# A change to a kernel

A Trainium2 kernel in Tile for eight cores. Each change is traced through the code before it is run; then its result is given, and at the end why.

## The inputs

From the reference program:

~~~python
D_MODEL = 1024
BATCH = 1
SEQ = 256
DEPTH = 2
HEAD_DIM = 64
ATTN_HEADS = 8
ATTN_WIDTH = ATTN_HEADS * HEAD_DIM
GLA_HEADS = 4
GLA_DK = 64
GLA_DV = 128
GLA_K_WIDTH = GLA_HEADS * GLA_DK
GLA_V_WIDTH = GLA_HEADS * GLA_DV
GLA_GATE_RANK = 16
GLA_TAU = 16.0
GLA_CHUNK = 64
MIX_WIDTH = ATTN_WIDTH + GLA_V_WIDTH
IN_WIDTH = 3 * ATTN_WIDTH + 2 * GLA_K_WIDTH + 2 * GLA_V_WIDTH + GLA_GATE_RANK
D_FF = -(-8 * D_MODEL // (3 * 256)) * 256
ROPE_THETA = 500000.0
ROPE_DIM = HEAD_DIM // 4
DILATED_PATTERNS = ((128, 1), (512, 4), (2048, 16))
N_PATTERNS = len(DILATED_PATTERNS)
N_KEYS = DILATED_PATTERNS[0][0] // DILATED_PATTERNS[0][1] + 1
Q_BLOCK = 128
RMS_EPS = 1e-6
kernel_name = "hymba_dilated_gla_hybrid"
F32 = jnp.float32
_drawn_inputs = setup_float32
def setup_float32(seed: int = 0) -> dict:
    key = jax.random.key(0)
    ks = jax.random.split(key, 16)
    L, D = DEPTH, D_MODEL
    def nrm(k, shape, fan_in):
        return jax.random.normal(k, shape, F32) * (fan_in ** -0.5)
    def gain(k, shape):
        return 1.0 + 0.05 * jax.random.normal(k, shape, F32)
    return {
        "x": jax.random.normal(ks[0], (BATCH, SEQ, D), F32),
        "mix_pre_norm": gain(ks[1], (L, D)),
        "mix_post_norm": gain(ks[2], (L, D)),
        "ffn_pre_norm": gain(ks[3], (L, D)),
        "ffn_post_norm": gain(ks[4], (L, D)),
        "w_in": nrm(ks[5], (L, D, IN_WIDTH), D),
        "gla_w_gate_up": nrm(ks[6], (L, GLA_GATE_RANK, GLA_K_WIDTH), GLA_GATE_RANK),
        "gla_b_gate": 0.1 * jax.random.normal(ks[7], (L, GLA_K_WIDTH), F32),
        "gla_out_norm": gain(ks[8], (L, GLA_V_WIDTH)),
        "attn_out_norm": gain(ks[9], (L, ATTN_WIDTH)),
        "w_out": nrm(ks[10], (L, MIX_WIDTH, D), MIX_WIDTH),
        "w_gate": nrm(ks[11], (L, D, D_FF), D),
        "w_up": nrm(ks[12], (L, D, D_FF), D),
        "w_down": nrm(ks[13], (L, D_FF, D), D_FF),
    }
def setup_float32(seed=0):
    import zlib
    import numpy as np
    out = dict(_drawn_inputs(seed))
    spreads = {}
    factors = {}
    for name, (base, spread) in spreads.items():
        noise = np.random.default_rng([zlib.crc32(name.encode()), seed]).standard_normal(out[name].shape)
        drawn = base * np.exp(spread * noise) if base else spread * noise
        out[name] = __import__('jax').numpy.asarray(drawn.astype(out[name].dtype))
    for name, factor in factors.items():
        out[name] = (out[name] * factor).astype(out[name].dtype)
    return out
def setup_inputs():
    return {k: jnp.asarray(v).astype(jnp.bfloat16) for k, v in setup_float32(0).items()}
~~~

## The kernel

This version passes the check below.

~~~python
import numpy as np
import ml_dtypes
import concourse.bass as bass
from concourse import mybir
A = mybir.ActivationFunctionType
O = mybir.AluOpType
BF = mybir.dt.bfloat16
F32 = mybir.dt.float32
CORES = ("core_a", "core_b", "hbm")
PAIRS = ("core_a", "core_b")
EPS = 1e-6
GROUPS = [list(range(8))]
def input_shard_spec():
    return {
        "x": (None, CORES, None),
        "gla_w_gate_up": (None, None, PAIRS),
        "gla_b_gate": (None, PAIRS),
        "w_gate": (None, None, CORES),
        "w_up": (None, None, CORES),
        "w_down": (None, CORES, None),
    }
def _decay_patterns():
    u = np.arange(128)[:, None]
    t = np.arange(128)[None, :]
    def level(half):
        mid = (t // (2 * half)) * 2 * half + half - 1
        return np.where(t > mid, (u > mid) & (u <= t), (u > t) & (u <= mid)) / 16.0
    ref = (t // 8) * 8 + 3
    base = (((u > ref) & (u <= t)).astype(float) - ((u > t) & (u <= ref))) / 16.0
    early, late = (u > t) / 16.0, (u <= t) / 16.0
    return np.concatenate(
        [base, early, level(8), -base, late, level(16), level(64), level(32), level(16)], axis=1
    )
def _block_masks():
    s = np.arange(128)[:, None]
    t = np.arange(128)[None, :]
    eight = (s // 16 == t // 16) & (s % 16 < 8) & (t % 16 >= 8)
    base = (s // 8 == t // 8) & (s <= t)
    return np.concatenate([eight, base], axis=1).astype(float)
def _rope():
    inv = 500000.0 ** (-(np.arange(8) * 2.0) / 16.0)
    ang = np.arange(256)[None, :] * inv[:, None]
    cos, sin = np.ones((64, 256)), np.zeros((64, 256))
    cos[0:8] = cos[8:16] = np.cos(ang)
    sin[0:8], sin[8:16] = np.sin(ang), -np.sin(ang)
    return np.concatenate([np.concatenate([cos / 8, cos]), np.concatenate([sin / 8, sin])], axis=1)
def _attn_mask():
    q = np.arange(256)[:, None]
    k = np.arange(256)[None, :]
    d = q - k
    mult = ((d >= 0) & (d <= 128)).astype(int) + ((d >= 0) & (d % 4 == 0)) + ((d >= 0) & (d % 16 == 0))
    m = np.where(mult > 0, np.log(np.maximum(mult, 1)), -30000.0)
    m = np.concatenate([m[0:128, 0:128], m[128:256, :]], axis=1)
    high = m.astype(ml_dtypes.bfloat16).astype(np.float64)
    return np.concatenate([high, m - high], axis=1)
def _square_consts():
    swap = np.zeros((128, 128))
    for base in (0, 64):
        for i in range(8):
            swap[base + i + 8, base + i] = 1
            swap[base + i, base + i + 8] = 1
    ones_h = np.zeros((128, 128))
    ones_h[0:64, 0:64] = 1.0 / 128
    ones_h[64:128, 64:128] = 1.0 / 512
    return np.concatenate([swap, ones_h], axis=1)
def kernel(tc, ins, outs):
    nc = tc.nc
    E = mybir.EngineType
    with tc.sbuf_pool(name="const", bufs=1) as cp, tc.sbuf_pool(name="wts", bufs=1) as wp, \
            tc.sbuf_pool(name="work", bufs=2) as sp, tc.sbuf_pool(name="once", bufs=1) as op, \
            tc.psum_pool(name="psum", bufs=7) as pp, \
            tc.psum_pool(name="pmain", bufs=1) as pm, \
            tc.manual_schedule(engines={E.PE, E.Activation, E.DVE}):
        _body(tc, ins, outs[0], cp, wp, sp, op, pp, pm)
def _body(tc, ins, out, cp, wp, sp, op, pp, pm):
    nc = tc.nc
    V, S, T, G = nc.vector, nc.scalar, nc.tensor, nc.gpsimd
    sync = mybir.DependencyInfo(mybir.DependencyClass.Sync, mybir.DependencyReason.DATA)
    LNEXP, SILU = "natural_log_exp_and_others", "silu_and_others"
    act = S.activation
    bf = lambda a: np.ascontiguousarray(a).astype(ml_dtypes.bfloat16)
    d_sq = nc.inline_tensor(bf(_square_consts()), name="c_sq")
    d_dec = nc.inline_tensor(bf(_decay_patterns()), name="c_dec")
    d_msk = nc.inline_tensor(bf(_block_masks()), name="c_msk")
    d_rope = nc.inline_tensor(bf(_rope()), name="c_rope")
    d_att = nc.inline_tensor(bf(_attn_mask()), name="c_att")
    def ps(cols=512, name="ps", dt=F32):
        return pp.tile([128, cols], dt, name=name, tag="ps")
    x_rows = cp.tile([32, 1024], BF, name="x_rows")
    nc.sync.dma_start(out=x_rows[:], in_=ins["x"][0, :, :])
    pid = nc.sync.partition_id()
    grow = [cp.tile([16, 128], BF, name="grow0"), cp.tile([64, 128], BF, name="grow1")]
    norm_rows = lambda n: ins[n].rearrange("l (k p) -> (l k) p", p=128)
    S.dma_start(out=grow[0][:], in_=norm_rows("mix_pre_norm"))
    S.preload_act_table_set(LNEXP)
    sq_c = cp.tile([128, 256], BF, name="sq_c")
    S.dma_start(out=sq_c[:], in_=d_sq[:])
    rope = cp.tile([128, 2, 256], BF, name="rope")
    att = cp.tile([128, 2, 384], BF, name="att")
    S.dma_start(out=rope[:], in_=d_rope[:].rearrange("p (a t) -> p a t", a=2))
    swap, ones_h = (sq_c[:, 128 * i:128 * i + 128] for i in range(2))
    ident = cp.tile([128, 128], BF, name="ident")
    G.memset(ident[:], 1.0)
    G.affine_select(ident[:], ident[:], [[1, 128]], O.is_equal, 0.0, base=0, channel_multiplier=-1)
    ident = ident[:]
    pick = cp.tile([64, 2, 16, 32], BF, name="pick")
    id4 = cp.tile([32, 4, 32], BF, name="id4")
    same_token = cp.tile([128, 128], BF, name="same_token")
    ones = cp.tile([128, 128], BF, name="ones")
    G.memset(ones[:], 1.0)
    G.tensor_copy(id4[:], ident[0:32, 0:32].unsqueeze(1).to_broadcast([32, 4, 32]))
    for j in range(2):
        G.tensor_copy(pick[:, j], ident[0:64, j:32:2].unsqueeze(2).to_broadcast([64, 16, 32]))
    dec = cp.tile([128, 1152], BF, name="dec")
    msk = cp.tile([128, 2, 128], BF, name="msk")
    w_in, w_g, w_u, w_d, w_o, w_gu = [], [], [], [], [], []
    def dma(after, **kw):
        i = nc.sync.dma_start(**kw)
        if after is not None:
            tc.add_manual_dep(i.ins, after.ins.name, sync, reason="paced load")
    def load_w_in(l, after):
        w = wp.tile([128, 8, 8, 64], BF, name=f"w_in{l}")
        src = ins["w_in"][l].rearrange("(k p) c -> p k c", p=128)
        gu = cp.tile([81, 64], BF, name=f"w_gu{l}")
        own = pid * 64
        pair = (pid // 2) * 64
        dma(after, out=w[:, :, 5, 0:16], in_=src[:, :, 3072:3088])
        dma(after, out=w[:, :, 4, :], in_=src[:, :, bass.ds(own + 2560, 64)])
        w_in.append(w[:].rearrange("p k a c -> p k (a c)"))
        w_gu.append(gu)
        cols = {0: own, 1: own + 512, 6: pair + 1536, 7: pair + 1792, 2: own + 1024, 3: own + 2048}
        def rest(after, which):
            for c in which:
                dma(after, out=w[:, :, c, :], in_=src[:, :, bass.ds(cols[c], 64)])
                if c == 0:
                    dma(after, out=gu[64:80, :], in_=ins["gla_w_gate_up"][l])
                    dma(after, out=gu[80:81, :], in_=ins["gla_b_gate"][l:l + 1, :])
        return rest
    def load_w_out(l, after, pieces, rows=slice(0, 4)):
        if 0 in pieces:
            w_o.append(wp.tile([128, 8, 1024], BF, name=f"w_out{l}"))
        for i in pieces:
            half, base = ((0, 512), (1, 0))[i % 2]
            lo, hi = 4 * (i // 2) + rows.start, 4 * (i // 2) + rows.stop
            dma(after, out=w_o[l][64 * half:64 * half + 64, lo:hi, :],
                in_=ins["w_out"][l, base + 64 * lo:base + 64 * hi, :].rearrange("(r p) d -> p r d", p=64))
    def load_ffn_in(l, after, names, chunks=slice(0, 8)):
        for name in names:
            to = {"w_gate": w_g, "w_up": w_u}[name]
            if chunks.start == 0:
                to.append(wp.tile([128, 8, 352], BF, name=f"{name}{l}"))
            dma(after, out=to[l][:, chunks, :], in_=ins[name][l].rearrange("(k p) c -> p k c", p=128)[:, chunks, :])
    def load_ffn_down(l, after):
        wd = wp.tile([128, 3, 1024], BF, name=f"w_d{l}")
        dma(after, out=wd[:, 0:2, :], in_=ins["w_down"][l, 0:256, :].rearrange("(f p) d -> p f d", p=128))
        dma(after, out=wd[0:96, 2, :], in_=ins["w_down"][l, 256:352, :])
        w_d.append(wd)
    rest_w_in = load_w_in(0, None)
    xt = cp.tile([128, 256], BF, name="xt")
    gains_t = [cp.tile([128, 2, 256], BF, name=f"gains_t{l}") for l in range(2)]
    def load_constants(after):
        rest_w_in(after, (0, 1))
        rest_w_in(after, (6, 7))
        dma(after, out=dec[:], in_=d_dec[:])
        dma(after, out=att[:], in_=d_att[:].rearrange("p (a t) -> p a t", a=2))
        rest_w_in(after, (2, 3))
        dma(after, out=msk[:], in_=d_msk[:].rearrange("p (a t) -> p a t", a=2))
    warm = cp.tile([128, 640], BF, name="warm")
    V.memset(warm[:], 0.0)
    ones_d = cp.tile([128, 128], BF, name="ones_d")
    V.memset(ones_d[:], 1.0 / 1024)
    ones_d = ones_d[:]
    eps = cp.tile([128, 1], F32, name="eps")
    V.memset(eps[:], EPS)
    gscale = cp.tile([128, 1], F32, name="gscale")
    V.memset(gscale[0:64], 0.125)
    V.memset(gscale[64:128], 1.0)
    glow = cp.tile([96, 256], BF, name="glow")
    V.memset(glow[64:96], 1.0)
    bank = pm.tile([128, 512], F32, name="bank")
    V.memset(bank[:], 0.0)
    psm = bank[:, 0:384].rearrange("p (j t) -> p j t", j=3)
    pay = cp.tile([128, 8, 64], BF, name="pay")
    G.memset(pay[64:128, :, 32:64], 0.0)
    def keep_warm(n, rhs=None):
        if n == 0:
            return
        junk = ps(512, "junk")
        for _ in range(n):
            r = warm[:, 128:640] if rhs is None else rhs
            T.matmul(junk[:, 0:r.free_size()], warm[:, 0:128], r, start=True, stop=True)
    rsx = cp.tile([128, 256], F32, name="rsx")
    G.memset(rsx[64:128], 1.0)
    gains = cp.tile([128, 80], F32, name="gains")
    gg = cp.tile([128, 24], F32, name="gg")
    h = cp.tile([128, 8, 32], F32, name="h")
    keep_warm(3)
    px, px2 = ps(256, "px", BF), ps(256, "px2", BF)
    for p in (px, px2):
        for k in range(8):
            T.transpose(p[:, 32 * k:32 * k + 32], x_rows[:, 128 * k:128 * k + 128], ident[0:32, 0:32])
    pg = ps(128, "pg", BF)
    T.transpose(pg[:, 0:16], grow[0][:], ident[0:16, 0:16])
    first_gains = V.tensor_copy(gains[:, 0:16], pg[:, 0:16])
    def transpose_gains():
        pg = ps(128, "pg", BF)
        T.transpose(pg[:, 0:64], grow[1][:], ident[0:64, 0:64])
        V.tensor_copy(gains[:, 16:80], pg[:, 0:64])
        V.tensor_tensor(gg[:, 0:16], gains[:, 16:32], gains[:, 32:48], O.mult)
        V.tensor_tensor(gg[:, 16:24], gains[:, 48:56], gains[:, 8:16], O.mult)
    def make_same_token():
        p = ps(128, "same")
        i4 = id4[:].rearrange("p g t -> p (g t)")
        T.matmul(p[:], i4, i4, start=True, stop=True)
        act(same_token[:], p[:], A.Copy, scale=1.0 / 1024)
    def turn_x():
        p = ps(256, "pxt")
        for g in range(4):
            T.matmul(p[32 * g:32 * g + 32, :], ident[0:32, 0:32], x_rows[:, 256 * g:256 * g + 256], start=True, stop=True)
        act(xt[:], p[:], A.Copy)
    def turn_gains(l):
        p = ps(512, "pgt")
        for i in range(2):
            for j in range(2):
                x = 4 * (2 * i + l)
                T.matmul(p[:, 256 * i + 128 * j:256 * i + 128 * j + 128],
                         pick[:, j, x:x + 4].rearrange("p g t -> p (g t)"), grow[1][0:64, :], start=True, stop=True)
        act(gains_t[l][:].rearrange("p i c -> p (i c)"), p[:], A.Copy)
    def bc(g, lo=0, n=8):
        return g[:, lo:lo + n].unsqueeze(2).to_broadcast([128, n, 32])
    def gain(kind, l, lo=0, n=8):
        return bc(gains, kind * 16 + l * 8 + lo, n)
    def over(rs, n=8):
        return rs[:].unsqueeze(1).to_broadcast([128, n, 32])
    rs_made = []
    def mean(out_, squares):
        for i, (sq, n) in enumerate(squares):
            for k in range(n):
                T.matmul(out_, ones_d, sq[:, k, :], start=i == 0 and k == 0,
                         stop=i == len(squares) - 1 and k == n - 1)
        return out_
    def rstd(ms):
        lg = sp.tile([128, 32], F32, name="lg")
        act(lg[:], ms, A.Ln, bias=eps[:])
        rs = sp.tile([128, 32], F32, name="rs")
        rs_made.append(act(rs[:], lg[:], A.Exp, scale=-0.5))
        return rs
    def exchange(parts, name, shape, **kw):
        got = [op.tile(s, p.dtype, name=f"{name}{i}") for i, (p, s) in enumerate(zip(parts, shape))]
        with tc.collective(replica_groups=GROUPS, shared_outs=[g[:] for g in got], sems=len(parts)) as cc:
            incs = []
            for g, p, sem in zip(got, parts, cc.sems):
                incs.append(cc.remote_dma_broadcast_einops(g[:], p[:], remote_sem=sem, **kw))
            for g, sem, inc in zip(got, cc.sems, incs):
                cc.wait_inc(sem, inc, acquire=[g[:]])
        return got
    GATHER = dict(repeat="R p f -> S p R f")
    def gather(parts, rs, early, loads):
        n = len(parts)
        ag = [sp.tile([128, 8, 64], BF, name=f"ag{i}") for i in range(n)]
        rsf = sp.tile([128, 8, 32], F32, name="rsf")
        with tc.collective(replica_groups=GROUPS, shared_outs=[a[:] for a in ag] + [rsf[:]], sems=n + 1) as cc:
            for i in range(n):
                inc = cc.remote_dma_broadcast_einops(ag[i][:], parts[i], remote_sem=cc.sems[i], **GATHER)
                cc.wait_inc(cc.sems[i], inc, acquire=[ag[i][:]])
            early(ag)
            loads(rs_made[-1])
            inc = cc.remote_dma_broadcast_einops(rsf[:], rs[:], remote_sem=cc.sems[n], **GATHER)
            cc.wait_inc(cc.sems[n], inc, acquire=[rsf[:]])
        return ag, rsf[:].rearrange("p r t -> p (r t)")
    IN_TURN, TURNED = ([(k // 2, k % 2) for k in range(8)], [(2 * (k % 2) + k // 4, k // 2 % 2) for k in range(8)])
    where = [IN_TURN]
    def chunk(ag, k):
        i, half = where[0][k]
        return ag[i][:, :, 32 * half:32 * half + 32]
    def proj(out_, w, lo, n, ag, ks=range(8), last=7):
        for k in ks:
            m = T.matmul(out_, w[:, k, lo:lo + n], chunk(ag, k), start=k == 0, stop=k == last)
        return m
    parts = []
    for i in range(4):
        hn = sp.tile([128, 64], BF, name=f"hn{i}")
        V.tensor_tensor(hn[:].rearrange("p (k t) -> p k t", k=2),
                        px[:, 64 * i:64 * i + 64].rearrange("p (k t) -> p k t", k=2), gain(0, 0, 2 * i, 2), O.mult)
        parts.append(hn[:])
    load_constants(first_gains)
    sq = sp.tile([128, 8, 32], BF, name="sq")
    act(sq[:].rearrange("p k t -> p (k t)"), px2[:], A.Square)
    pn = ps(32, "pn")
    rs2 = rstd(mean(pn[:], [(sq, 8)]))
    hms = [None]
    early_load = [None]
    make_same_token()
    turn_x()
    GROUPED = ((0, 4), (4, 2), (6, 2))
    def post_norm(part, kind, l, both, hg, keep):
        pw, mg, own, squares, cross, own_sq = [], [], [], [], [], []
        pn = ps(32, "pn")
        def squared(kind, src, n):
            sq = sp.tile([128, n, 32], BF, name=f"{kind}{len(squares)}")
            act(sq[:], src, A.Square)
            return sq
        def mean_of(i):
            for k in range(GROUPED[i][1]):
                T.matmul(pn[:], ones_d, squares[i][:, k, :], start=i == 0 and k == 0, stop=i == 2 and k == 1)
        for i, (lo, n) in enumerate(GROUPED):
            p = part(i)
            pw.append(p)
            squares.append(squared("sq", p, n))
            g = sp.tile([128, n, 32], BF, name=f"mg{i}")
            V.tensor_tensor(g[:], p, bc(both, lo, n), O.mult)
            mg.append(g)
            g = sp.tile([128, n, 32], F32, name=f"own{i}")
            V.tensor_tensor(g[:], p, gain(kind, l, lo, n), O.mult)
            own.append(g)
            c = sp.tile([128, n, 32], BF, name=f"cross{i}")
            G.tensor_tensor(c[:], h[:, lo:lo + n], g[:], O.mult)
            cross.append((c, n))
            if i == 1 and kind == 3:
                own_sq.append((squared("own_sq0", own[0][:], 4), 4))
        for i in range(3):
            mean_of(i)
        rs = rstd(pn[:])
        keep_warm(1)
        parts = [sp.tile([128, 64], BF, name=f"hn{i}") for i in range(4)]
        t = [sp.tile([128, 2, 32], BF, name=f"t{i}") for i in range(4)]
        def scaled(i):
            g = mg[max(i - 1, 0)]
            g = g[:, 2 * i:2 * i + 2] if i < 2 else g[:]
            V.tensor_tensor(t[i][:], g, over(rs, 2), O.mult)
        def added(i):
            V.tensor_tensor(parts[i][:].rearrange("p (k t) -> p k t", k=2), t[i][:], hg[:, 2 * i:2 * i + 2], O.add)
        scaled(0)
        added(0)
        q = sp.tile([128, 32], F32, name="q")
        V.tensor_tensor(q[:], rs[:], rs[:], O.mult)
        for i in range(len(own_sq), 3):
            n = GROUPED[i][1]
            own_sq.append((squared(f"own_sq{i}", own[i][:], n), n))
        pc = ps(64, "pc")
        mean(pc[:, 0:32], cross)
        mean(pc[:, 32:64], own_sq)
        keep_warm(keep)
        ms = sp.tile([128, 32], F32, name="ms")
        new = sp.tile([128, 32], F32, name="hms")
        scaled(1)
        scaled(2)
        added(1)
        V.scalar_tensor_tensor(ms[:], pc[:, 0:32], 2.0, rs[:], O.mult, O.mult)
        V.tensor_tensor(q[:], pc[:, 32:64], q[:], O.mult)
        V.tensor_tensor(ms[:], ms[:], hms[0][:], O.add)
        scaled(3)
        added(2)
        V.tensor_tensor(new[:], ms[:], q[:], O.add)
        added(3)
        early_load[0] = V.tensor_scalar(new[:], new[:], 0.0, None, O.max)
        hms[0] = new
        rs2 = rstd(new[:])
        def finish():
            for g, (lo, n) in zip(own, GROUPED):
                V.tensor_tensor(g[:], g[:], over(rs, n), O.mult)
                V.tensor_tensor(h[:, lo:lo + n], h[:, lo:lo + n], g[:], O.add)
        return [p[:] for p in parts], rs2, finish
    def turned_norm(l, mixed, ht, hg, both):
        own, mg, hn, parts = [], [], [], []
        ss, ss2 = (sp.tile([128, 2], BF, name=n) for n in ("ss", "ss2"))
        pw = [ps(128, f"pw{j}") for j in range(2)]
        for i in range(2):
            for j in range(2):
                for r in range(4 * i, 4 * i + 4):
                    for g in range(4):
                        c = 256 * g + 128 * j
                        T.matmul(pw[j][32 * g:32 * g + 32, :], mixed[i][:, r % 4 // 2, r % 2, :], w_o[l][:, r, c:c + 128],
                                 start=r == 0, stop=r == 7)
        for j, p in enumerate(pw):
            sq = op.tile([128, 128], BF, name="sqt")
            with nc.allow_low_precision(reason="eight partial sums of squares, rounded once each"):
                act(sq[:], p[:], A.Square, accum_out=ss[:, j:j + 1])
            m = op.tile([128, 128], BF, name=f"mgt{j}")
            V.tensor_tensor(m[:], p[:], both[:, 128 * j:128 * j + 128], O.mult)
            mg.append(m)
        pn = ps(1, "pnc")
        for j in range(2):
            T.matmul(pn[:], same_token[:], ss[:, j:j + 1], start=j == 0, stop=j == 1)
        for j in range(2):
            hn.append(ps(128, f"phn{j}"))
            T.matmul(hn[j][:], hg[:, 128 * j:128 * j + 128], ident, start=True, stop=False)
        keep_warm(3)
        for j in range(2):
            o = op.tile([128, 128], F32, name=f"ownt{j}")
            V.tensor_tensor(o[:], pw[j][:], gains_t[l][:, 0, 128 * j:128 * j + 128], O.mult)
            own.append(o)
        rs = column_rstd(pn[:], "mix")
        new = op.tile([128, 256], F32, name="ht_new")
        scale = sp.tile([128, 128], BF, name="scale")
        V.tensor_scalar(scale[:], ident, rs[:], None, O.mult)
        for j in range(2):
            T.matmul(hn[j][:], mg[j][:], scale[:], start=False, stop=True)
            parts.append(sp.tile([128, 128], BF, name=f"hnb{j}"))
        keep_warm(3)
        act(parts[0][:], hn[0][:], A.Copy)
        for j in range(2):
            cols = slice(128 * j, 128 * j + 128)
            V.scalar_tensor_tensor(new[:, cols], own[j][:], rs[:], ht[:, cols], O.mult, O.add)
            if j == 0:
                V.tensor_copy(parts[1][:], hn[1][:])
        pms = ps(32, "pms")
        for j in range(2):
            sq = sp.tile([128, 128], BF, name="sqt")
            with nc.allow_low_precision(reason="eight partial sums of squares, rounded once each"):
                act(sq[:], new[:, 128 * j:128 * j + 128], A.Square, accum_out=ss2[:, j:j + 1])
            d = sp.tile([128, 32], BF, name=f"diag{j}")
            V.tensor_scalar(d[:], same_token[:, 0:32], ss2[:, j:j + 1], None, O.mult)
            T.matmul(pms[:], ones[:], d[:], start=j == 0, stop=j == 1)
        keep_warm(0)
        rs2 = rstd(pms[:])
        if l == 0:
            hms[0] = sp.tile([128, 32], F32, name="hms")
            V.tensor_copy(hms[0][:], pms[:])
        return [p[:, 64 * i:64 * i + 64] for p in parts for i in range(2)], rs2, new
    def turn(out_, src, ks, **kw):
        for i, k in enumerate(ks):
            g = k // 2
            T.matmul(out_[32 * g:32 * g + 32, 128 * (k % 2):128 * (k % 2) + 128], src[:, i, :], ident, **kw)
    def column_mean(out_, sq, lo, n):
        for k in range(n):
            for g in range(4):
                T.matmul(out_[32 * g:32 * g + 32], sq[:, k, :], ones_d[:, 0:1], start=lo + k == 0, stop=lo + k == 7)
    def column_rstd(ms, name):
        lg, rs = (sp.tile([128, 1], F32, name=f"{n}_{name}") for n in ("lg", "rs"))
        act(lg[:], ms, A.Ln, bias=eps[:])
        act(rs[:], lg[:], A.Exp, scale=-0.5)
        return rs
    turned = {}
    def split_h():
        high, low = turned["split"] = [op.tile([128, 8, 32], BF, name=n) for n in ("h_high", "h_low")]
        act(high[:], h[:], A.Copy)
        V.tensor_tensor(low[:], h[:], high[:], O.subtract)
    def turn_h():
        p = ps(256, "pht")
        for k in range(8):
            for i, src in enumerate(turned["split"]):
                turn(p, src[:, k:k + 1], (k,), start=i == 0, stop=i == 1)
        turned["h"] = cp.tile([128, 256], F32, name="ht")
        act(turned["h"][:], p[:], A.Copy)
    def turn_back(ht):
        high, low = (op.tile([128, 256], BF, name=n) for n in ("ht_high", "ht_low"))
        act(high[:], ht[:], A.Copy)
        V.tensor_tensor(low[:], ht[:], high[:], O.subtract)
        return high, low
    def turn_back_2(split):
        p = ps(256, "phb")
        for j in range(2):
            c = slice(128 * j, 128 * j + 128)
            for i, src in enumerate(split):
                T.matmul(p[:, c], src[:, c], ident, start=i == 0, stop=i == 1)
        for j in range(2):
            c = slice(128 * j, 128 * j + 128)
            act(h[:].rearrange("p (g j) t -> p j g t", j=2)[:, j], p[:, c].rearrange("p (g t) -> p g t", g=4), A.Copy)
    def output(part):
        pn, pt = ps(1, "pnc"), ps(256, "pmt")
        mg, squares = [], []
        for i, (lo, n) in enumerate(GROUPED):
            p = part(i)
            sq = sp.tile([128, n, 32], BF, name=f"sq{i}")
            act(sq[:], p, A.Square)
            squares.append(sq)
            g = sp.tile([128, n, 32], BF, name=f"mg{i}")
            V.tensor_tensor(g[:], p, bc(gains, 56 + lo, n), O.mult)
            mg.append(g)
            if i == 1:
                column_mean(pn, squares[0], *GROUPED[0])
        for i in (1, 2):
            column_mean(pn, squares[i], *GROUPED[i])
        for g, (lo, n) in zip(mg, GROUPED):
            turn(pt, g, range(lo, lo + n), start=True, stop=True)
        rs = column_rstd(pn[:], "out")
        rows = cp.tile([128, 256], BF, name="rows")
        V.scalar_tensor_tensor(rows[:], pt[:], rs[:], turned["h"][:], O.mult, O.add)
        fin = cp.tile([128, 8, 256], BF, name="fin")
        quarters = [slice(32 * i, 32 * i + 32) for i in range(4)]
        with tc.collective(replica_groups=GROUPS, shared_outs=[fin[p] for p in quarters], sems=4) as cc:
            for p, sem in zip(quarters, cc.sems):
                inc = cc.remote_dma_broadcast_einops(fin[p], rows[p], remote_sem=sem, **GATHER)
                cc.wait_inc(sem, inc, acquire=[fin[p]])
        dst = out[0].rearrange("(r p) (g d) -> g p r d", p=32, g=4)
        for g in range(4):
            (nc.sync, nc.scalar)[g % 2].dma_start(out=dst[g], in_=fin[32 * g:32 * g + 32])
    halves = ((0, slice(0, 128)), (1, slice(128, 384)))
    for l in range(2):
        w = w_in[l]
        psc, pd, pqk = [ps(128, "psc0"), ps(256, "psc1")], ps(256, "pd"), ps(256, "pqk")
        B = {}
        def att_mask():
            for c, cols in halves:
                for i in range(2):
                    T.matmul(psc[c][:], ident, att[:, i, cols], start=i == 0, stop=False, skip_group_check=True)
        def early(ag):
            keep_warm(0 if l else 2)
            if l == 0:
                proj(pd[0:80, :], w, 256, 80, ag)
                keep_warm(1)
                return
            att_mask()
            B["pv"] = ps(256, "pv")
            for ks in ((0, 1), (2, 3)):
                proj(pd[0:80, :], w, 256, 80, ag, ks)
                proj(pqk[:], w, 0, 128, ag, ks)
            proj(pd[0:80, :], w, 256, 80, ag, range(4, 8))
            proj(pqk[:], w, 0, 128, ag, range(4, 8))
        def loads(m):
            if l:
                load_w_out(l, early_load[0], range(4))
                load_ffn_in(l, early_load[0], ("w_gate", "w_up"), slice(0, 4))
        ag, rsf = gather(parts, rs2, early, loads)
        G.tensor_copy(rsx[0:64], rsf[0:64])
        rsv = sp.tile([128, 256], F32, name="rsv")
        G.tensor_copy(rsv[0:64], rsf[0:64])
        G.tensor_tensor(rsv[64:128], rsf[64:128], rsf[64:128], O.mult)
        t1, t2 = (sp.tile([128, 256], BF, name=f"t{i}") for i in (1, 2))
        gr, gc, sig = (sp.tile([64, 256], F32, name=n) for n in ("gr", "gc", "sig"))
        ab, zc = (sp.tile([128, 128], F32, name=n) for n in ("ab", "zc"))
        la = sp.tile([128, 2, 64], BF, name="la")
        gqk = sp.tile([128, 2, 256], BF, name="gqk")
        ex = sp.tile([128, 2, 4, 128], BF, name="ex")
        x0, x1 = (sp.tile([128, 2, 3, 128], BF, name=n) for n in ("x0", "x1"))
        qk_t = sp.tile([64, 2, 256], BF, name="qk_t")
        q_t, k_t = qk_t[:, 0], qk_t[:, 1]
        mx, sm, rc = (sp.tile([128, 2], F32, name=n) for n in ("mx", "sm", "rc"))
        prob, p_t = (sp.tile([128, 384], BF, name=n) for n in ("prob", "p_t"))
        vt = sp.tile([128, 256], BF, name="vt")
        vv, dg = (sp.tile([128, 2, 128], BF, name=n) for n in ("vv", "dg"))
        am = sp.tile([128, 3, 128], BF, name="am")
        a8 = sp.tile([128, 2, 2, 128], BF, name="a8")
        def s_glow():
            m = V.tensor_tensor(glow[64:80, :], pd[64:80, :], rsf[64:80], O.mult)
            if l == 0:
                load_w_out(l, m, (0, 1))
                for i, n in enumerate(("mix_post_norm", "ffn_pre_norm", "ffn_post_norm")):
                    dma(m, out=grow[1][16 * i:16 * i + 16, :], in_=norm_rows(n))
                for i, n in enumerate(("gla_out_norm", "attn_out_norm")):
                    dma(m, out=grow[1][48:64, 64 * i:64 * i + 64], in_=ins[n].rearrange("l (r p) -> (l r) p", p=64))
                load_w_out(l, m, (2,))
                load_w_out(l, m, (3,), slice(0, 2))
        def s_pz():
            B["pz"] = pz = ps(128, "pz")
            for j in range(2):
                T.matmul(pz[:, 64 * j:64 * j + 64], glow[64:81, 128 * j:128 * j + 128], w_gu[l][64:81, :],
                         start=True, stop=True)
        def s_ab():
            act(ab[:], B["pz"][:], A.Abs)
            act(ab[:], ab[:], A.Exp, scale=-1.0)
            act(ab[:], ab[:], A.Ln, bias=1.0)
        def s_zc():
            V.tensor_scalar(zc[:], B["pz"][:], -160.0, 0.0, O.max, O.min)
        def s_la():
            V.tensor_tensor(la[:].rearrange("p j k -> p (j k)"), zc[:], ab[:], O.subtract)
        def s_gr():
            V.tensor_tensor(gr[:], pd[0:64, :], rsf[0:64], O.mult)
        def s_gc():
            V.tensor_scalar(gc[:], gr[:], -80.0, None, O.max)
        def s_sig(i):
            act(sig[:], (gc, sig, sig)[i][:], (A.Exp, A.Ln, A.Exp)[i], scale=(-1.0, 1.0, -1.0)[i], bias=(0.0, 1.0, 0.0)[i])
        def s_pqk(ks):
            proj(pqk[:], w, 0, 128, ag, ks)
        def s_pgk(ks):
            if 0 in ks:
                B["pgk"] = ps(256, "pgk")
            proj(B["pgk"][:], w, 384, 128, ag, ks)
        def s_pv(ks):
            if 0 in ks and l == 0:
                B["pv"] = ps(256, "pv")
            proj(B["pv"][:], w, 128, 128, ag, ks)
        def s_t(i):
            V.tensor_tensor((t1, t2)[i][:], pqk[:], rope[:, i, :], O.mult)
        def s_rope(c):
            if c == 0:
                B["prq"] = ps(512, "prq")
            p = B["prq"][0:64, 256 * c:256 * c + 256]
            T.matmul(p, ident[:, 64 * c:64 * c + 64], t1[:], start=True, stop=False)
            T.matmul(p, swap[:, 64 * c:64 * c + 64], t2[:], start=False, stop=True)
        def s_gqk():
            act(gqk[:, 0], B["pgk"][:], A.Copy, scale=gscale[:])
            with tc.high_priority():
                G.tensor_copy(gqk[0:64, 1], gqk[64:128, 0])
                G.tensor_copy(gqk[64:128, 1], gqk[0:64, 0])
        def s_pe(j):
            B[f"pe{j}"] = pe = ps(512, f"pe{j}")
            if j == 0:
                T.matmul(pe[0:64, :], la[:, j, :], dec[:, 0:512], start=True, stop=True)
            else:
                for lo, hi, at in ((0, 128, 0), (512, 640, 128), (256, 512, 256)):
                    T.matmul(pe[0:64, at:at + hi - lo], la[:, j, :], dec[:, lo:hi], start=True, stop=True)
            T.matmul(pe[64:128, :], la[:, j, :], dec[:, 640:1152], start=True, stop=True)
        def s_ex(j):
            act(ex[:, j].rearrange("p s t -> p (s t)"), B[f"pe{j}"][:], A.Exp)
        def s_x0(j):
            t = slice(128 * j, 128 * j + 128)
            V.tensor_tensor(x0[:, j], ex[:, j, 0:3], gqk[:, 0, t].unsqueeze(1).to_broadcast([128, 3, 128]), O.mult)
        def s_x1(j):
            t = slice(128 * j, 128 * j + 128)
            (G, V)[j].tensor_tensor(x1[:, j], ex[:, j, 1:4], gqk[:, 1, t].unsqueeze(1).to_broadcast([128, 3, 128]), O.mult)
        def s_qk_t():
            V.tensor_tensor(qk_t[:], B["prq"][0:64, :].rearrange("p (c t) -> p c t", c=2),
                            rsf[0:64].unsqueeze(1).to_broadcast([64, 2, 256]), O.mult)
        def s_score():
            T.matmul(psc[0][:], q_t[:, 0:128], k_t[:, 0:128], start=False, stop=True, skip_group_check=True)
            T.matmul(psc[1][:], q_t[:, 128:256], k_t[:], start=False, stop=True, skip_group_check=True)
        def s_max(c):
            V.reduce_max(mx[:, c:c + 1], psc[c][:], axis=mybir.AxisListType.X, negate=True)
        def s_prob(c):
            act(prob[:, halves[c][1]], psc[c][:], A.Exp, bias=mx[:, c:c + 1], accum_out=sm[:, c:c + 1])
        def s_rc():
            V.reciprocal(rc[:], sm[:])
        def s_dg(i):
            V.tensor_scalar(dg[:, i], ident, rc[:, i:i + 1], None, O.mult)
        def s_gla(j):
            for slot, half in ((0, 64), (1, 32), (2, 16)):
                for a in range(0, 128, 2 * half):
                    T.matmul(psm[a:a + half, j, a + half:a + 2 * half], x0[64:128, j, (slot + 1) % 3, a:a + half],
                             x1[64:128, j, slot, a + half:a + 2 * half], start=True, stop=True)
            if j:
                T.matmul(psm[:, 2, :], x1[0:64, 0, 0], x0[0:64, 1, 1], start=True, stop=True)
            B[f"p8{j}"] = p8 = ps(256, f"p8{j}")
            for s in (1, 2):
                T.matmul(p8[:, 128 * s - 128:128 * s], x1[0:64, j, s], x0[0:64, j, (s + 1) % 3], start=True, stop=True)
        def s_am():
            act(am[:], psm, A.Copy)
        def s_a8(j):
            V.tensor_tensor(a8[:, j], B[f"p8{j}"][:].rearrange("p (a t) -> p a t", a=2), msk[:], O.mult)
        def s_vt():
            V.tensor_tensor(vt[:], B["pv"][:], rsv[:], O.mult)
        def s_pvt():
            B["pvt"] = ps(256, "pvt", BF)
            for j in range(2):
                T.transpose(B["pvt"][:, 128 * j:128 * j + 128], vt[:, 128 * j:128 * j + 128], ident)
        def s_vv():
            act(vv[:].rearrange("p j c -> p (j c)"), B["pvt"][:], A.Copy)
        def s_pt():
            B["pt"] = pt = ps(384, "pt")
            T.matmul(pt[:, 0:128], prob[:, 0:128], dg[:, 0], start=True, stop=True)
            T.matmul(pt[:, 128:256], prob[:, 128:256], dg[:, 1], start=True, stop=True)
            T.matmul(pt[:, 256:384], prob[:, 256:384], dg[:, 1], start=True, stop=True)
        def s_p_t():
            act(p_t[:], B["pt"][:], A.Copy)
        if l == 0:
            s_glow(); keep_warm(1); s_gr(); s_pz(); s_pqk(range(8)); s_ab(); s_gc(); s_sig(0); s_zc()
            s_la(); s_t(0); s_pgk(range(0, 2)); s_t(1); s_rope(0); s_sig(1); s_rope(1); s_pe(0); s_qk_t()
            s_pgk(range(2, 4)); s_sig(2); s_ex(0); s_pgk(range(4, 6)); s_pgk(range(6, 8)); att_mask(); s_score(); s_pe(1); s_pv(range(0, 2))
            s_gqk(); s_pv(range(2, 4)); s_max(1); s_x0(0); s_ex(1); s_max(0); s_x0(1); s_prob(1); s_prob(0)
            s_pv(range(4, 6)); s_x1(1); s_pv(range(6, 8)); s_x1(0); s_rc(); s_gla(0); s_vt(); s_dg(1); s_gla(1)
            s_am(); s_dg(0); s_pvt(); s_vv(); keep_warm(0); s_pt(); s_p_t(); s_a8(0); s_a8(1)
        else:
            s_glow(); s_t(0); s_gr(); s_t(1); s_pgk(range(0, 2)); s_pz(); s_ab(); s_pgk(range(2, 4)); s_pgk(range(4, 6))
            s_pgk(range(6, 8)); s_rope(0); s_zc(); s_gc(); s_la(); s_rope(1); s_pe(1); s_qk_t(); s_pe(0)
            s_gqk(); s_sig(0); s_ex(0); s_ex(1); s_score(); s_pv(range(0, 2)); keep_warm(0); s_max(1); s_max(0)
            s_x0(0); s_prob(1); s_sig(1); s_prob(0); s_x1(0); s_sig(2); s_x1(1); s_pv(range(2, 4)); s_pv(range(4, 6))
            s_x0(1); s_pv(range(6, 8)); s_vt(); s_gla(0); s_gla(1); s_rc(); s_dg(1); s_pvt(); s_dg(0)
            s_pt(); s_a8(0); keep_warm(1); keep_warm(1); s_am(); s_a8(1); s_vv(); s_p_t()
        G.tensor_tensor(pay[0:64, :, 32:64], gr[:].rearrange("p (r t) -> p r t", r=8),
                        sig[:].rearrange("p (r t) -> p r t", r=8), O.mult)
        done = []
        for j in range(2):
            po = ps(128, f"po{j}")
            gv = vv[:, j, 64:128]
            T.matmul(po[0:64, :], gv, am[:, j], start=True, stop=False)
            if j == 1:
                T.matmul(po[0:64, :], vv[:, 0, 64:128], am[:, 2], start=False, stop=False)
            for a in range(2):
                T.matmul(po[0:64, :], gv, a8[:, j, a], start=False, stop=a == 1)
            T.matmul(po[64:128, :], vv[:, 0, 0:64], p_t[:, 128 * j:128 * j + 128], start=True, stop=j == 0)
            if j == 1:
                T.matmul(po[64:128, :], vv[:, 1, 0:64], p_t[:, 256:384], start=False, stop=True)
            m = V.tensor_tensor(pay[:, 4 * j:4 * j + 4, 0:32], po[:].rearrange("p (r t) -> p r t", r=4),
                                rsx[:, 128 * j:128 * j + 128].rearrange("p (r t) -> p r t", r=4), O.mult)
            done.append(m)
        if l == 0:
            load_w_out(l, done[0], (3,), slice(2, 4))
            transpose_gains()
            turn_gains(0)
        if l == 0:
            keep_warm(4)
            load_ffn_in(l, done[0], ("w_gate", "w_up"))
        else:
            split_h()
            keep_warm(3)
            turn_h()
            turn_gains(1)
            keep_warm(0)
            for c in range(4, 8, 2):
                load_ffn_in(l, m, ("w_gate", "w_up"), slice(c, c + 2))
        got, = exchange([pay], "got", [[128, 8, 64]], rearrange="R p S f -> S p R f")
        o_sq = sp.tile([128, 8, 32], BF, name="o_sq")
        V.tensor_tensor(o_sq[:], got[:, :, 0:32], got[:, :, 0:32], O.mult)
        og = sp.tile([128, 4, 2, 32], BF, name="og")
        V.tensor_tensor(og[0:64].rearrange("p a b t -> p (a b) t"), got[0:64, :, 0:32], got[0:64, :, 32:64], O.mult)
        head_gain = gains[:, 64 + 8 * l:72 + 8 * l].unsqueeze(2).to_broadcast([128, 8, 32])
        V.tensor_tensor(og[64:128].rearrange("p a b t -> p (a b) t"), got[64:128, :, 0:32], head_gain[64:128], O.mult)
        V.tensor_tensor(og[0:64].rearrange("p a b t -> p (a b) t"), og[0:64].rearrange("p a b t -> p (a b) t"),
                        head_gain[0:64], O.mult)
        pn = ps(128, "pnh")
        for b in range(2):
            T.matmul(pn[0:64, :].rearrange("p (a t) -> p a t", a=4), ones_h[:, 0:64],
                     o_sq[:].rearrange("p (a b) t -> p a b t", b=2)[:, :, b, :], start=b == 0, stop=b == 1)
        for r in range(8):
            T.matmul(pn[64:128, :].rearrange("p (a t) -> p a t", a=4), ones_h[:, 64:128],
                     o_sq[:, r, :].unsqueeze(1).to_broadcast([128, 4, 32]), start=r == 0, stop=r == 7)
        rh = sp.tile([128, 4, 32], F32, name="rh")
        act(rh[:].rearrange("p a t -> p (a t)"), pn[:], A.Ln, bias=eps[:])
        act(rh[:], rh[:], A.Exp, scale=-0.5)
        mixed = [sp.tile([128, 2, 2, 32], BF, name=f"mixed{i}") for i in range(2)]
        for i in range(2):
            V.tensor_tensor(mixed[i][:], og[:, 2 * i:2 * i + 2],
                            rh[:, 2 * i:2 * i + 2].unsqueeze(2).to_broadcast([128, 2, 2, 32]), O.mult)
        ht = turned["h"] if l else xt
        both = op.tile([128, 256], F32, name="both_t")
        V.tensor_tensor(both[:], gains_t[l][:, 0], gains_t[l][:, 1], O.mult)
        hgt = op.tile([128, 256], BF, name="hgt")
        V.tensor_tensor(hgt[:], ht[:], gains_t[l][:, 1], O.mult)
        keep_warm(3)
        state = {}
        EVEN, ODD = range(0, 8, 2), range(1, 8, 2)
        def gate_up(out_, wt, f, ag, ks):
            for k in ks:
                T.matmul(out_[:], wt[:, k, 128 * f:128 * f + 128], chunk(ag, k), start=k == 0, stop=k == 7)
        def narrow(out_, ag, ks):
            for k in ks:
                for b, (wt, c) in enumerate(((w_g, 256), (w_g, 288), (w_g, 320), (w_u, 320))):
                    T.matmul(out_[32 * b:32 * b + 32, :], wt[l][:, k, c:c + 32], chunk(ag, k), start=k == 0, stop=k == 7)
        def early(ag):
            where[0] = TURNED
            state["g"], state["u"] = ps(256, "pg0"), ps(256, "pu0")
            gate_up(state["g"], w_g[l], 0, ag, EVEN)
            gate_up(state["u"], w_u[l], 0, ag, EVEN)
        def loads(m):
            load_ffn_down(l, m)
            if l == 0:
                state["rest"] = load_w_in(1, m)
                state["rest"](m, (0, 1, 6, 7))
        parts, rs2, turned["h"] = turned_norm(l, mixed, ht, hgt, both)
        ag, rsf = gather(parts, rs2, early, loads)
        S.preload_act_table_set(SILU)
        hid = sp.tile([128, 3, 256], BF, name="hid")
        def scaled_by_rs(name, src, lo=0, n=128):
            o = sp.tile([128, 256], F32, name=name)
            V.tensor_tensor(o[lo:lo + n], src, rsf[lo:lo + n], O.mult)
            return o
        def silu(gt, n=128):
            si = sp.tile([128, 256], F32, name="si")
            act(si[0:n], gt[0:n], A.Silu)
            return si
        def hidden(f, up, si, n=128):
            V.tensor_tensor(hid[0:n, f, :], up[0:n], si[0:n], O.mult)
        if l == 0:
            split = turn_back(turned["h"])
        pa, pb = ps(256, "pa"), ps(256, "pb")
        narrow(pa, ag, (*EVEN, *ODD))
        for k in EVEN:
            for b in range(4):
                c, kb = 256 + 32 * (b % 2), k + b // 2
                T.matmul(pb[32 * b:32 * b + 32, :], w_u[l][:, kb, c:c + 32], chunk(ag, kb), start=k == 0, stop=k == 6)
        pgt, pup = state["g"], state["u"]
        gate_up(pgt, w_g[l], 0, ag, ODD)
        gate_up(pup, w_u[l], 0, ag, ODD)
        gt = scaled_by_rs("gt", pa[0:96, :], n=96)
        si2 = silu(gt, 96)
        up2, odd = (sp.tile([128, 256], F32, name=n) for n in ("up2", "odd"))
        V.tensor_tensor(up2[64:96], pa[96:128, :], rsf[96:128], O.mult)
        act(odd[0:64], pb[64:128, :], A.Copy)
        gt = scaled_by_rs("gt", pgt[:])
        si0 = silu(gt)
        V.tensor_tensor(up2[0:64], pb[0:64, :], odd[0:64], O.add)
        up = scaled_by_rs("up", pup[:])
        V.tensor_tensor(up2[0:64], up2[0:64], rsf[0:64], O.mult)
        hidden(0, up, si0)
        hidden(2, up2, si2, 96)
        pgt, pup = ps(256, "pg1"), ps(256, "pu1")
        gate_up(pgt, w_g[l], 1, ag, (*EVEN, *ODD))
        gate_up(pup, w_u[l], 1, ag, (*EVEN, *ODD))
        gt = scaled_by_rs("gt", pgt[:])
        si1 = silu(gt)
        up = scaled_by_rs("up", pup[:])
        hidden(1, up, si1)
        S.preload_act_table_set(LNEXP)
        where[0] = IN_TURN
        parts = [sp.tile([128, 8, 2, 32], BF, name=f"pay2{q}") for q in range(4)]
        ahead = 5
        pdn = [ps(256, f"pdn{d}") for d in range(ahead)]
        def down(d, fs):
            for f in fs:
                n = 96 if f == 2 else 128
                T.matmul(pdn[d][:], w_d[l][0:n, f, 128 * d:128 * d + 128], hid[0:n, f, :], start=f == 0, stop=f == 1)
        for d in range(ahead):
            down(d, (0, 2))
        for d in range(8):
            if d < ahead:
                down(d, (1,))
            else:
                pdn.append(ps(256, f"pdn{d}"))
                down(d, (0, 2, 1))
            src = pdn[d][:].rearrange("p (r t) -> p r t", r=8)
            if d % 2:
                m = act(parts[d // 2][:, :, 1, :], src, A.Copy)
                if l == 0 and d == 7:
                    state["rest"](m, (2, 3))
            else:
                V.tensor_copy(parts[d // 2][:, :, 0, :], src)
        parts = [p[:].rearrange("p r k t -> p r (k t)") for p in parts]
        part = exchange(parts, "part", [[128, 8, 64]] * 4, rearrange="R p S f -> S p R f")
        if l == 0:
            turn_back_2(split)
            hg = sp.tile([128, 8, 32], BF, name="hg")
            V.tensor_tensor(hg[:], h[:], gain(0, 1), O.mult)
        def sum_part(i):
            lo, n = GROUPED[i]
            pf = ps(128, f"pf{i}")
            if i == 2 and l == 0:
                keep_warm(1)
            for q in range(lo // 2, (lo + n) // 2):
                for r in range(8):
                    T.matmul(pf[:, 64 * q - 32 * lo:64 * q - 32 * lo + 64], ident, part[q][:, r, :], start=r == 0, stop=r == 7)
            return pf[:, 0:32 * n].rearrange("p (k t) -> p k t", k=n)
        if l == 0:
            parts, rs2, finish = post_norm(sum_part, 3, l, gg[:, 16:24], hg, keep=1)
            finish()
        else:
            output(sum_part)
~~~

## The check

Each version is built for the chip and then run in the instruction-level simulator with its race detector on. The run must end, and the outputs must be finite and agree with the reference within bounds. A version can fail by a data race, a semaphore race, a deadlock, NaN or inf, wrong values, a read of memory that it has not written, or a refusal by the build. The simulator fills memory that was never written with NaN and refuses most reads of bytes that still belong to an earlier tile. Tile gives a tile its slot at its first write; tiles of one tag take their slots in the order in which the code first writes them, while other ready work may be reordered; a deadlock over slots is found when the kernel is built.

## Change 1, to the kernel above

~~~diff
--- before.py
+++ after.py
@@ -646,7 +646,7 @@
         if l == 0:
             s_glow(); keep_warm(1); s_gr(); s_pz(); s_pqk(range(8)); s_ab(); s_gc(); s_sig(0); s_zc()
             s_la(); s_t(0); s_pgk(range(0, 2)); s_t(1); s_rope(0); s_sig(1); s_rope(1); s_pe(0); s_qk_t()
-            s_pgk(range(2, 4)); s_sig(2); s_ex(0); s_pgk(range(4, 6)); s_pgk(range(6, 8)); att_mask(); s_score(); s_pe(1); s_pv(range(0, 2))
+            s_pgk(range(2, 4)); s_sig(2); s_ex(0); s_pgk(range(4, 6)); s_score(); s_pgk(range(6, 8)); s_pe(1); att_mask(); s_pv(range(0, 2))
             s_gqk(); s_pv(range(2, 4)); s_max(1); s_x0(0); s_ex(1); s_max(0); s_x0(1); s_prob(1); s_prob(0)
             s_pv(range(4, 6)); s_x1(1); s_pv(range(6, 8)); s_x1(0); s_rc(); s_gla(0); s_vt(); s_dg(1); s_gla(1)
             s_am(); s_dg(0); s_pvt(); s_vv(); keep_warm(0); s_pt(); s_p_t(); s_a8(0); s_a8(1)
~~~

### Trace

1. The diff has one hunk, in the layer 0 schedule line.
 - `s_score()` moves to just after `s_pgk(range(4, 6))`, ahead of `s_pgk(range(6, 8))`.
 - `s_pe(1)` moves to just after `s_pgk(range(6, 8))`.
 - `att_mask()`, formerly ahead of `s_score()`, now stands after `s_pe(1)` and before `s_pv(range(0, 2))`.
 - Touched: PSUM tiles `psc[0]` (128 columns), `psc[1]` (256 columns), `pgk`, `pe1` and `pv` of tag `ps` (7 slots); SBUF `att` and `qk_t`. No shape, index or explicit semaphore changes. Layer 1 is untouched.

2. Slots first. Can the new order change slot allocation or close a cycle? First writes of tag `ps` around the change were pgk, prq, pe0, psc0, psc1, pe1, pv. After the change psc0 and psc1 are first written by `s_score`, then pe1, then pv; pgk already took its slot in `s_pgk(range(0, 2))`. The sequence is identical. At psc0, the older tiles release through `s_gr`, `s_zc`, `s_t(1)`, `s_qk_t` and `s_ex(0)`, all of which precede this point in the listed order and need nothing from the PE instructions behind it. pgk, still live, holds one slot. No cycle appears.

3. Are `s_score`'s operands ready? It reads `q_t` and `k_t`, both views of `qk_t`, written by `s_qk_t()` on the previous schedule line from `prq`. That write is traced earlier, so Tile puts the wait. `att_mask` reads `att`, loaded in `load_constants`, and `ident`, both traced long before. The operands are legal and written.

4. Accumulation flags on psc[0], with `c = 0`, `cols = 0:128`:
 - `att_mask`: `start=i == 0, stop=False`, so i=0 is start=True and i=1 is start=False.
 - `s_score`: `start=False, stop=True`.
 Old order: high mask overwrites, low mask adds, q·k adds. Result: mask + q·k.
 New order: q·k goes first with start=False, into a freshly taken bank. Then i=0 has start=True: the Trainium skill's PSUM page states that such a matmul clears the written bits over the whole 2 KiB bank in its quadrants and overwrites its output. Output is [128, 128], the same elements `s_score` wrote, in all four quadrants. The q·k sum is gone. Then i=1 adds the low mask. Result: mask alone.

5. psc[1], columns 128:384 of `att`, is the same: `s_score` writes [128, 256], then the start=True matmul replaces all 256 columns. No q·k survives there either. Could scheduling restore the old order? `tc.manual_schedule` names E.PE, and both write the same tile, so write order is preserved; TensorE matmuls complete in program order.

6. What does the first `s_score` matmul meet in the bank? It accumulates where bits remain set from an earlier `ps` tile, such as `junk` or `pd`, and overwrites where clear. Whether the simulator counts that accumulate as a refused read of an earlier tile's bytes is not decided by the printed lines. `skip_group_check=True` is on every matmul of these groups, so the group check is skipped. Any stale value or NaN mixed in is overwritten by step 4's start=True before a reader comes, so it does not travel.

7. Readers: `s_max(1)` and `s_max(0)` on DVE, then `s_prob`, stand after `att_mask` in the trace, so they wait for the last mask matmul. Values are log multiplicities 0 to log 3, or -30000. Each row has its diagonal with d=0, so the max is at least 0, `sm` is at least 1, and `s_rc` is finite. Masked entries go to 0. Nothing non-finite arises.

8. Is the loss large enough to see? Without q·k, layer 0 softmax weights depend on position only: each query takes a multiplicity-weighted average of v. The inputs are normalised and weights are scaled by fan-in, so true scores have spread near 1 after the 1/8 in `_rope`. Weights are therefore off by factors around e. `attn_out_norm` rescales the half-width attention output and passes it into `w_out`, so the error is not suppressed before layer 1 and the output.

9. Remaining moves: `s_pe(1)` needs `la` and `dec`, ready earlier; `s_gqk` still follows the last `s_pgk`. Both close by those orders.

10. Ranking: the overwrite of the scores is certain on every schedule and gives finite, wrong attention in layer 0. A refusal at the first accumulate onto an earlier tile's bytes is possible, and would come sooner, but no printed line establishes it. The forecast is wrong values.

Verdict before the run: it gives wrong values (chance of passing: 3 in 100).

### Result

The version read memory that it had not written, or went out of bounds.

~~~text
concourse.bass_interp.WorkerFailure: Worker process crashed during simulation: 1 (exit code 1), 2 (exit code 1), 3 (exit code 1), 5 (exit code 1), 7 (exit code 1), 8 (exit code 1)
Worker 1 raised RuntimeError: Attempt to read data for psum tensor psc0_235 (id: 9) accessed memory that's potentially conflicting with
- junk_308 (line 88, id: 15)
(The other workers' errors are in this exception's `raised`, and on stderr.)
~~~

## Trying a fix

The message says that an access to `psc0_235` (id 9) would read bytes potentially conflicting with `junk_308` (id 15, line 88). In layer 0 the change puts `s_score()` before `att_mask()`, so the first matmul into `psc[0]` has `start=False`: it accumulates, which reads the bank before any matmul of this tile has written it. Step 6 left this read undecided. Step 4's overwrite by the mask's `start=i == 0` stands behind it, and step 5 finds both faults in `psc[1]`. A repair can let the scores open and the last mask matmul close each layer 0 group. Setting the flags by `l` does this in the changed order; moving `att_mask()` back would undo part of the change. Layer 1 still writes the mask first and keeps its flags.

~~~diff
--- before.py
+++ after.py
@@ -495,5 +495,5 @@
             for c, cols in halves:
                 for i in range(2):
-                    T.matmul(psc[c][:], ident, att[:, i, cols], start=i == 0, stop=False, skip_group_check=True)
+                    T.matmul(psc[c][:], ident, att[:, i, cols], start=l == 1 and i == 0, stop=l == 0 and i == 1, skip_group_check=True)
         def early(ag):
             keep_warm(0 if l else 2)
@@ -605,6 +605,6 @@
                             rsf[0:64].unsqueeze(1).to_broadcast([64, 2, 256]), O.mult)
         def s_score():
-            T.matmul(psc[0][:], q_t[:, 0:128], k_t[:, 0:128], start=False, stop=True, skip_group_check=True)
-            T.matmul(psc[1][:], q_t[:, 128:256], k_t[:], start=False, stop=True, skip_group_check=True)
+            T.matmul(psc[0][:], q_t[:, 0:128], k_t[:, 0:128], start=l == 0, stop=l == 1, skip_group_check=True)
+            T.matmul(psc[1][:], q_t[:, 128:256], k_t[:], start=l == 0, stop=l == 1, skip_group_check=True)
         def s_max(c):
             V.reduce_max(mx[:, c:c + 1], psc[c][:], axis=mybir.AxisListType.X, negate=True)
~~~

Each layer 0 score matmul now overwrites its whole tile, and the two mask matmuls add to it, so neither the stale read nor the lost scores remain. The first-write order of tag `ps` stays pgk, prq, pe0, psc0, psc1, pe1, pv, so the 7 slots suffice as before. Only the order of the fp32 sums differs, which is small against the bounds. The remaining risk is an ordering fault that the crash hid. Chance of passing: 94 in 100.

The patched version passed the check.

The run confirms that with the flags chosen by `l` the layer 0 order scores, then mask, passes; the patched version was not run on a chip. The patch cures the refused read and the overwrite that step 4 found, adds no order and gives up no part of the change. The two edits were tested only together. One reading is false: "step 5 finds both faults in `psc[1]`"; step 5 finds only the overwrite.

## Why change 1 failed

A matmul without `first_mm` adds wherever the written bit is set, as the PSUM page of the Trainium skill states, so it reads its destination; the check refuses most reads of bytes that still belong to an earlier tile, this one included. `skip_group_check=True` does not lift that. Before the change the `start=i == 0` mask matmul wrote each tile first.

A chip would be harmed, though not by a refusal: layer 0 would use the mask without q·k (not run).

The trace in hindsight. Step 6 reached the deciding place and left it open: "is not decided by the printed lines". The check says that most reads of bytes that still belong to an earlier tile are refused; the missing link was that an accumulate counts as a read of its destination, which the add-where-set rule already implies. Step 6 also set aside stale bytes because a later start=True hides them, but the refusal comes at the access.

Step 10 then ranked the late wrong values ahead of an event that it admitted comes sooner. Steps 4 and 5 hold: the overwrite that they describe is a second fault, behind the refusal, and the patched version lacks it.

Step 2 kept the slot order right, but never asked whose bytes psc0 inherited.

To carry over. When matmuls of one PSUM group are reordered, check that the first matmul into a newly taken slot has start=True, or that the tile was set to zero before it, and that no later matmul of the group has start=True, which would discard the sum so far. With start=False on a tile not yet written, the first matmul also reads the previous tile's bytes where their written bits are set, and the check refuses that read before any wrong result is seen.
